# A change to a kernel

A Trainium2 kernel in Tile for eight cores. Each change is traced through the code before it is run; then its result is given, and at the end why.

## The inputs

From the reference program:

~~~python
D_MODEL = 2048
BATCH = 1
SEQ = 512
DEPTH = 1
HEAD_DIM = 128
N_Q_HEADS = 8
N_KV_HEADS = 2
Q_GROUP = N_Q_HEADS // N_KV_HEADS
ATTN_W = N_Q_HEADS * HEAD_DIM
KV_W = N_KV_HEADS * HEAD_DIM
Q_BLOCK = 128
ROPE_AXIS_DIM = HEAD_DIM // 2
ROPE_THETA = 10000.0
GRID_W = 64
CONV_W = D_MODEL // 2
CONV_K = 3
OFF_Q = 0
OFF_K = OFF_Q + ATTN_W
OFF_V = OFF_K + KV_W
OFF_CH = OFF_V + KV_W
OFF_CB = OFF_CH + CONV_W
OFF_CC = OFF_CB + CONV_W
OFF_GA = OFF_CC + CONV_W
OFF_GC = OFF_GA + D_MODEL
W_IN = OFF_GC + D_MODEL
PEER_HEADS = 8
PEER_N_KEYS = 128
PEER_N_EXPERTS = PEER_N_KEYS * PEER_N_KEYS
PEER_DK = 256
PEER_HALF = PEER_DK // 2
PEER_TOPK = 16
PEER_CHUNK = 128
PLE_DIM = 256
EPS = 1e-6
kernel_name = 'hybrid_gqa_shortconv_peer_encoder_block'
_drawn_inputs = setup_float32
def setup_float32(seed: int = 0) -> dict:
    key = jax.random.key(0)
    ks = jax.random.split(key, 20)
    f32 = jnp.float32
    nrm = lambda k, shape, s: jax.random.normal(k, shape, f32) * s
    gain = lambda k, shape: 1.0 + 0.05 * jax.random.normal(k, shape, f32)
    return {
        'x': nrm(ks[0], (BATCH, SEQ, D_MODEL), 1.0),
        'p': nrm(ks[1], (DEPTH, BATCH, SEQ, PLE_DIM), 1.0),
        'g_mix': gain(ks[2], (DEPTH, D_MODEL)),
        'w_in': nrm(ks[3], (DEPTH, D_MODEL, W_IN), D_MODEL ** -0.5),
        'g_q': gain(ks[4], (DEPTH, HEAD_DIM)),
        'g_k': gain(ks[5], (DEPTH, HEAD_DIM)),
        'conv_w': nrm(ks[6], (DEPTH, CONV_K, CONV_W), CONV_K ** -0.5),
        'w_attn_out': nrm(ks[7], (DEPTH, ATTN_W, D_MODEL), ATTN_W ** -0.5),
        'w_conv_out': nrm(ks[8], (DEPTH, CONV_W, D_MODEL), CONV_W ** -0.5),
        'w_out': nrm(ks[9], (DEPTH, D_MODEL, D_MODEL), D_MODEL ** -0.5),
        'g_ffn': gain(ks[10], (DEPTH, D_MODEL)),
        'w_peer_q': nrm(ks[11], (DEPTH, D_MODEL, PEER_HEADS * PEER_DK), D_MODEL ** -0.5),
        'peer_sub_keys': nrm(ks[12], (DEPTH, PEER_HEADS, 2, PEER_N_KEYS, PEER_HALF), PEER_HALF ** -0.5),
        'peer_u': nrm(ks[13], (DEPTH, PEER_N_EXPERTS, D_MODEL), D_MODEL ** -0.5),
        'peer_v': nrm(ks[14], (DEPTH, PEER_N_EXPERTS, D_MODEL), PEER_HEADS ** -0.5),
        'g_ple': gain(ks[15], (DEPTH, D_MODEL)),
        'w_ple': nrm(ks[16], (DEPTH, PLE_DIM, D_MODEL), PLE_DIM ** -0.5),
        'w_ple_gate': nrm(ks[17], (DEPTH, D_MODEL, D_MODEL), D_MODEL ** -0.5),
    }
def setup_float32(seed=0):
    import zlib
    import numpy as np
    out = dict(_drawn_inputs(seed))
    spreads = {}
    factors = {'g_q': 8.0, 'g_k': 7.56, 'g_ple': 6.606}
    for name, (base, spread) in spreads.items():
        noise = np.random.default_rng([zlib.crc32(name.encode()), seed]).standard_normal(out[name].shape)
        drawn = base * np.exp(spread * noise) if base else spread * noise
        out[name] = __import__('jax').numpy.asarray(drawn.astype(out[name].dtype))
    for name, factor in factors.items():
        out[name] = (out[name] * factor).astype(out[name].dtype)
    return out
def setup_inputs():
    return {k: jnp.asarray(v).astype(jnp.bfloat16) for k, v in setup_float32(0).items()}
~~~

## The kernel

This version passes the check below. Parts that the changes do not touch are left out, as marked.

~~~python
import contextlib
import numpy as np
import concourse.bass as bass
from concourse import mybir
from concourse.libnrt import PhysicalAddress
from concourse.replica_groups import get_dma_mask_from_physical, logical_to_physical_core_id
BF = mybir.dt.bfloat16
FP16 = mybir.dt.float16
F32 = mybir.dt.float32
U32 = mybir.dt.uint32
ALU = mybir.AluOpType
ACTF = mybir.ActivationFunctionType
AX = ("core_a", "core_b", "hbm")
GROUPS = [list(range(8))]
K = 1024
EPS = 1e-6
SEQ, D = 512, 2048
OFF_K, OFF_V, OFF_CH, OFF_CB, OFF_CC, OFF_GA, OFF_GC = 1024, 1280, 1536, 2560, 3584, 4608, 6656
def input_shard_spec():
    return {
        "p": (None, None, AX, None),
        "conv_w": (None, None, AX),
        "w_attn_out": (None, None, AX),
        "w_conv_out": (None, None, AX),
        "w_out": (None, AX, None),
        "w_peer_q": (None, None, AX),
        "peer_sub_keys": (None, AX, None, None, None),
        "peer_u": (None, AX, None),
        "peer_v": (None, AX, None),
    }
def _tables():
    inv = 10000.0 ** (-np.arange(0, 64, 2, dtype=np.float32) / 64.0)
    p = np.arange(128)
    row = np.stack([2 * i + p // 64 for i in range(4)], 1).astype(np.float32)
    ang = np.concatenate(
        [(row[:, :, None] * inv[None, None, :]).reshape(128, 128), (p % 64).astype(np.float32)[:, None] * inv[None, :]], 1
    )
    return np.concatenate([np.cos(ang), np.sin(ang)], axis=1).astype(np.float32)
def kernel(tc, ins, outs):
    nc = tc.nc
    out = outs[0]
    eye = np.concatenate([np.eye(128), np.tile(np.arange(128), (128, 1))], axis=1).astype(np.float16)
    eye_d = nc.inline_tensor(eye, name="eye")
    tab_d = nc.inline_tensor(_tables(), name="tables")
    tk = _tables().reshape(128, 2, 160)
# ... lines 46 to 59 left out
    own = nc.sync.snap(pid * 128)
    own2 = nc.sync.snap(pid * 256)
    tok = nc.sync.snap(pid * 64)
    st = contextlib.ExitStack()
    with st:
        st.enter_context(tc.manual_schedule(engines={mybir.EngineType.PE, mybir.EngineType.SP}))
        mem = st.enter_context(tc.tile_pool(name="mem", bufs=1))
        psp = st.enter_context(tc.tile_pool(name="psp", bufs=8, space=bass.MemoryType.PSUM))
        def T(name, shape, dt, off):
            return mem.tile(shape, dt, name=name, offset=int(off))
        nps = [0]
        def P(dt=F32):
            nps[0] += 1
            n = 512 if dt == F32 else 1024
            return psp.tile([128, n], dt, name=f"ps{nps[0]}", tag="bank")
        B0 = 192 * K
        c16 = T("c16", [128, 256], FP16, 98 * K)
        tabs = T("tabs", [128, 320], F32, 96 * K)
        identb = T("identb", [128, 128], BF, B0)
        halfb = T("halfb", [128, 128], BF, B0 + 512)
        iota = T("iota", [128, 128], FP16, B0 + 768)
        onesb = T("onesb", [128, 128], BF, B0 + 1024)
        identf2 = T("identf2", [128, 128], F32, B0 + 1536)
        gv = T("gv", [128, 64], F32, B0 + 2048)
        keysT = T("keysT", [128, 2, 128], F32, B0 + 2304)
        xoT = T("xoT", [128, 16, 64], BF, B0 + 3328)
        x1 = T("x1", [128, 16, 64], F32, B0 + 5376)
        small = B0 + 9472
        epst = T("epst", [128, 1], F32, small + 800)
        nc.gpsimd.memset(epst[:], EPS)
        mhalf = T("mhalf", [128, 1], F32, small + 768)
        nc.gpsimd.memset(mhalf[:], -0.5)
        def rsqrt(dst, src, shape):
            nc.gpsimd.tensor_tensor(out=dst, in0=src, in1=mhalf[:].to_broadcast(shape), op=ALU.pow)
        gr = T("gr", [64, 128], BF, small)
        nc.vector.memset(gr[:], 0.0)
        warm = T("warm", [128, 1], F32, small + 928)
        nc.scalar.activation(out=warm[:], in_=epst[:], func=ACTF.Sqrt)
        xts = []
        for i in range(4):
            t = T(f"x{i}", [128, D], BF, 40 * K + 4 * K * i)
            nc.sync.dma_start(out=t[:], in_=ins["x"][0, 128 * i : 128 * (i + 1), :])
            xts.append(t)
            if i == 0:
                nc.sync.dma_start(out=c16[:], in_=eye_d[:, :])
            if i == 1:
                for k, nm in enumerate(("g_mix", "g_ffn", "g_ple")):
                    nc.sync.dma_start(out=gr[16 * k : 16 * k + 16, :], in_=ins[nm][0].rearrange("(a b) -> a b", b=128))
                nc.sync.dma_start(out=gr[50:53, :], in_=ins["conv_w"][0])
        w_in = ins["w_in"][0].rearrange("(k p) n -> p k n", p=128)
        def load_w(name, off, cols, base):
            t = T(name, [128, 16, cols], BF, base)
            nc.sync.dma_start(out=t[:], in_=w_in[:, :, bass.ds(off, cols)])
            return t
        wga = load_w("wga", own2 + OFF_GA, 256, 24 * K)
        gqb = T("gqb", [128, 2, 128], BF, 101 * K)
        nc.sync.dma_start(out=gqb[:, 0, :], in_=ins["g_q"][0:1, :].to_broadcast([128, 128]))
        nc.sync.dma_start(out=gqb[:, 1, :], in_=ins["g_k"][0:1, :].to_broadcast([128, 128]))
        wkv = T("wkv", [128, 16, 256], BF, 0)
        for c, off in enumerate((kvo + OFF_K, kvo + OFF_V)):
            nc.sync.dma_start(out=wkv[:, :, 128 * c : 128 * (c + 1)], in_=w_in[:, :, bass.ds(off, 128)])
            if c == 0:
                tabk = T("tabk", [128, 128], F32, 109 * K)
                nc.sync.dma_start(out=tabk[:], in_=tabk_d[bass.ds(ktile, 1)].rearrange("a p f -> p (a f)"))
                nc.sync.dma_start(out=tabs[:], in_=tab_d[:, :])
        wq = load_w("wq", own, 128, 8 * K)
        wch = load_w("wch", own + OFF_CH, 128, 12 * K)
        wcc = load_w("wcc", own + OFF_CC, 128, 16 * K)
        wcb = load_w("wcb", own + OFF_CB, 128, 20 * K)
        nc.vector.memset(onesb[:], 1.0)
        identh = c16[:, 0:128]
        nc.gpsimd.tensor_copy(identb[:], identh)
        nc.gpsimd.tensor_copy(iota[:], c16[:, 128:256])
        gps = P(BF)
        nc.tensor.transpose(gps[:, 0:64], gr[:], identb[0:64, 0:64])
        identh2 = T("identh", [128, 128], FP16, B0 + 256)
        nc.gpsimd.tensor_copy(identh2[:], identh)
        nc.gpsimd.tensor_copy(identf2[:], identh)
        nc.gpsimd.tensor_scalar(out=halfb[:], in0=identh, scalar1=0.5, scalar2=None, op0=ALU.mult)
        gqk = T("gqk", [128, 2, 128], F32, 99 * K)
        gqs = T("gqs", [128, 2, 128], F32, 100 * K)
        nc.gpsimd.tensor_copy(gqk[:], gqb[:])
        gh = gqk[:].rearrange("p n (a h j) -> p (n a) h j", a=2, h=2)
        gsh = gqs[:].rearrange("p n (a h j) -> p (n a) h j", a=2, h=2)
        nc.gpsimd.tensor_scalar(out=gsh[:, :, 0, :], in0=gh[:, :, 1, :], scalar1=-1.0, scalar2=None, op0=ALU.mult)
        nc.gpsimd.tensor_copy(gsh[:, :, 1, :], gh[:, :, 0, :])
        ra = T("ra", [128, 4, 128], F32, 104 * K)
        rb = T("rb", [128, 4, 128], F32, 106 * K)
        rka = T("rka", [128, 1, 128], F32, 108 * K)
        rkb = T("rkb", [128, 1, 128], F32, 108 * K + 512)
        for dst, tb, g4, n, lo, nt in (
            (rka, tabk, gqk, 1, 0, 1), (rkb, tabk, gqs, 1, 64, 1), (ra, tabs, gqk, 0, 0, 4), (rb, tabs, gqs, 0, 160, 4),
        ):
            d5 = dst[:].rearrange("p i (a h j) -> p i a h j", a=2, h=2)
            g5 = g4[:, n, :].rearrange("p (a h j) -> p a h j", a=2, h=2)
            crow = tb[:, lo : lo + 32 * nt].rearrange("p (i j) -> p i j", j=32)
            ccol = tb[:, lo + 32 * nt : lo + 32 * nt + 32]
            for h in range(2):
                nc.gpsimd.tensor_tensor(
                    out=d5[:, :, 0, h, :], in0=crow, in1=g5[:, 0, h, :].unsqueeze(1).to_broadcast([128, nt, 32]),
                    op=ALU.mult,
                )
                nc.gpsimd.tensor_tensor(
                    out=d5[:, :, 1, h, :], in0=ccol.unsqueeze(1).to_broadcast([128, nt, 32]),
                    in1=g5[:, 1, h, :].unsqueeze(1).to_broadcast([128, nt, 32]), op=ALU.mult,
                )
        ssq = T("ssq", [128, 4, 2], F32, small + 256)
        rst = T("rst", [128, 4], F32, small + 288)
        hps = [P(FP16) for _ in range(8)]
        xns = [T(f"xn{i}", [128, D], FP16, 128 * K + 4 * K * i) for i in range(4)]
        def square(i):
            ca = 1152 if i == 3 else 1472
            nc.scalar.activation(out=xns[i][:, 0:ca], in_=xts[i][:, 0:ca], func=ACTF.Square, accum_out=ssq[:, i, 0:1])
            nc.vector.scalar_tensor_tensor(
                out=xns[i][:, ca:D], in0=xts[i][:, ca:D], scalar=1.0, in1=xts[i][:, ca:D], op0=ALU.mult, op1=ALU.mult,
                accum_out=ssq[:, i, 1:2],
            )
        def norm_stat(i):
            nc.vector.tensor_tensor(out=ssq[:, i, 0:1], in0=ssq[:, i, 0:1], in1=ssq[:, i, 1:2], op=ALU.add)
            nc.scalar.activation(
                out=ssq[:, i, 0:1], in_=ssq[:, i, 0:1], func=ACTF.Sqrt, scale=1.0 / D, bias=epst[:]
            )
        def norm_mult(i):
            nc.vector.reciprocal(rst[:, i : i + 1], ssq[:, i, 0:1])
            for cs in (slice(0, 1024), slice(1024, D)) if i == 3 else (slice(0, D),):
                nc.vector.tensor_scalar(
                    out=xns[i][:, cs], in0=xts[i][:, cs], scalar1=rst[:, i : i + 1], scalar2=None, op0=ALU.mult
                )
        def x_transposes(i):
            for dt in range(16):
                o = 256 * (dt % 4) + 128 * (i % 2)
                nc.tensor.transpose(
                    hps[4 * (i // 2) + dt // 4][:, o : o + 128], xns[i][:, 128 * dt : 128 * (dt + 1)], c16[:, 0:128]
                )
        hT = T("hT", [128, 16, 512], FP16, 144 * K)
        def h_evac(hf, on_act):
            for dt in range(16):
                o = 256 * (dt % 4)
                src = hps[4 * hf + dt // 4][:, o : o + 256]
                dst = hT[:, dt, 256 * hf : 256 * hf + 256]
                if dt in on_act:
                    nc.scalar.activation(out=dst, in_=src, func=ACTF.Copy, scale=gv[:, dt : dt + 1])
                else:
                    nc.vector.tensor_scalar(out=dst, in0=src, scalar1=gv[:, dt : dt + 1], scalar2=None, op0=ALU.mult)
        def zhalf(ps, w, c0, hf):
            for dt in range(16):
                nc.tensor.matmul(
                    ps[:, 256 * hf : 256 * hf + 256], lhsT=w[:, dt, c0 : c0 + 128],
                    rhs=hT[:, dt, 256 * hf : 256 * hf + 256], start=(hf == 0 and dt == 0), stop=(dt == 15),
                    skip_group_check=True,
                )
        square(0)
        norm_stat(0)
        square(1)
        norm_mult(0)
        x_transposes(0)
        nc.vector.tensor_copy(gv[:], gps[:, 0:64])
        norm_stat(1)
        square(2)
        norm_mult(1)
        x_transposes(1)
        norm_stat(2)
        square(3)
        norm_mult(2)
        h_evac(0, (1, 3, 5, 7, 9, 11, 13, 15))
        gap = [P(), P()]
        zhalf(gap[0], wga, 0, 0)
        x_transposes(2)
        norm_stat(3)
        norm_mult(3)
        x_transposes(3)
        zhalf(gap[1], wga, 128, 0)
        h_evac(1, (1, 3, 6, 8, 11, 13))
        zhalf(gap[0], wga, 0, 1)
        zhalf(gap[1], wga, 128, 1)
        identh = identh2
        def zcol(w, c0=0):
            ps = P()
            for dt in range(16):
                nc.tensor.matmul(
                    ps[:], lhsT=w[:, dt, c0 : c0 + 128], rhs=hT[:, dt, :], start=(dt == 0), stop=(dt == 15)
                )
            return ps
        def gate_tanh(nm, pss, off):
            res = []
            for ct, ps in enumerate(pss):
                sg = T(f"sg{nm}{ct}", [128, 512], F32, off + 2 * K * ct)
                nc.scalar.activation(out=sg[:], in_=ps[:], func=ACTF.Tanh, scale=0.5)
                res.append(sg)
            return res
        def evac(i, dst, src):
            if i % 2 == 0:
                nc.scalar.copy(dst, src)
            else:
                nc.vector.tensor_copy(dst, src)
        u_in = ins["peer_u"][0].rearrange("(i j) d -> i j d", j=128)
        UN = [40, 44, 24, 28]
        un, uT = [], []
        def load_un(e):
            t = T(f"un{e}", [128, D], BF, UN[e] * K)
            nc.sync.dma_start(out=t[:], in_=u_in[e])
            un.append(t)
        def transpose_un():
            e = len(uT)
            ut = T(f"uT{e}", [128, 16, 128], BF, 64 * K + 4 * K * e)
            for hh in range(2):
                ps = P(BF)
                for j in range(8):
                    dt = 8 * hh + j
                    nc.tensor.transpose(ps[:, 128 * j : 128 * (j + 1)], un[e][:, 128 * dt : 128 * (dt + 1)], identb[:])
                evac(0 if e else hh, ut[:, 8 * hh : 8 * hh + 8, :].rearrange("p a b -> p (a b)"), ps[:])
            uT.append(ut)
        qq = T("qq", [128, 4, 128], FP16, 116 * K)
        qkT = T("qkT", [128, 2, 512], FP16, 114 * K)
        qst = T("qst", [128, 5, 2], F32, small + 832)
        kvs = T("kvs", [128, 256], BF, 101 * K + 512)
        kva = T("kva", [128, 8, 256], BF, 160 * K)
        def norm_rope(ps, n, s0, sq, qn, t1, t2, a_tab, b_tab, dst):
            for k in range(n):
                nc.scalar.activation(
                    out=sq[:, k, :], in_=ps[:, 128 * k : 128 * k + 128], func=ACTF.Square,
                    accum_out=qst[:, s0 + k, 0:1],
                )
            nc.scalar.activation(
                out=qst[:, s0 : s0 + n, 0], in_=qst[:, s0 : s0 + n, 0], func=ACTF.Sqrt, scale=1.0 / 128.0, bias=epst[:]
            )
            nc.vector.reciprocal(qst[:, s0 : s0 + n, 1], qst[:, s0 : s0 + n, 0])
            for k in range(n):
                nc.vector.tensor_scalar(
                    out=qn[:, k, :], in0=ps[:, 128 * k : 128 * k + 128], scalar1=qst[:, s0 + k, 1:2], scalar2=None,
                    op0=ALU.mult,
                )
            nc.gpsimd.tensor_tensor(out=t1[:], in0=qn[:], in1=a_tab, op=ALU.mult)
            qnh = qn[:].rearrange("p n (a h j) -> p (n a) h j", a=2, h=2)
            t2h = t2[:].rearrange("p n (a h j) -> p (n a) h j", a=2, h=2)
            rbh = b_tab.rearrange("p n (a h j) -> p (n a) h j", a=2, h=2)
            for h in range(2):
                nc.vector.tensor_tensor(
                    out=t2h[:, :, h, :], in0=qnh[:, :, 1 - h, :], in1=rbh[:, :, h, :], op=ALU.mult
                )
            nc.vector.tensor_tensor(out=dst, in0=t1[:], in1=t2[:], op=ALU.add)
        kvp = P()
        for dt in range(16):
            nc.tensor.matmul(
                kvp[:, 0:256], lhsT=hT[:, dt, bass.ds(ptok, 128)], rhs=wkv[:, dt, :], start=(dt == 0), stop=(dt == 15)
            )
        nc.scalar.copy(kvs[:, 128:256], kvp[:, 128:256])
        norm_rope(
            kvp, 1, 4, T("ksq", [128, 1, 128], F32, 119 * K), T("kn", [128, 1, 128], F32, 119 * K + 512),
            T("kt1", [128, 1, 128], F32, 117 * K), T("kt2", [128, 1, 128], F32, 117 * K + 512), rka[:], rkb[:],
            kvs[:, 0:128].bitcast(FP16).unsqueeze(1),
        )
        with tc.collective(replica_groups=GROUPS, shared_outs=[kva[:]], sems=1) as cc:
            inc = cc.remote_dma_broadcast_einops(kva[:], kvs[:], remote_sem=cc.sems[0], repeat="R p f -> S p R f")
            cc.wait_inc(cc.sems[0], inc, acquire=[kva[:]])
        wgc = T("wgc", [128, 16, 256], BF, 32 * K)
        nc.gpsimd.tensor_copy(wgc[0:1, 0, 0:1], kvs[0:1, 0:1])
        nc.sync.dma_start(out=wgc[:], in_=w_in[:, :, bass.ds(own2 + OFF_GC, 256)])
        wao = T("wao", [128, 8, 256], BF, 56 * K)
        nc.sync.dma_start(out=wao[:], in_=ins["w_attn_out"][0].rearrange("(k p) n -> p k n", p=128))
        wco = T("wco", [128, 8, 256], BF, 60 * K)
        nc.sync.dma_start(out=wco[:], in_=ins["w_conv_out"][0].rearrange("(k p) n -> p k n", p=128))
        wo = T("wo", [128, 2, D], BF, 176 * K)
        nc.sync.dma_start(out=wo[:], in_=ins["w_out"][0].rearrange("(k p) n -> p k n", p=128))
        wpq = T("wpq", [128, 16, 256], BF, 184 * K)
        nc.sync.dma_start(out=wpq[:], in_=ins["w_peer_q"][0].rearrange("(k p) n -> p k n", p=128))
        keysn = T("keysn", [128, 2, 128], BF, 174 * K + 64)
        nc.sync.dma_start(out=keysn[:], in_=ins["peer_sub_keys"][0, 0].rearrange("a n c -> n a c"))
        xo = T("xo", [64, D], BF, 168 * K)
        nc.sync.dma_start(out=xo[:], in_=ins["x"][0, bass.ds(tok, 64), :])
        for hh in range(2):
            ps = P()
            for k in range(2):
                i = 2 * hh + k
                for dt in range(16):
                    nc.tensor.matmul(
                        ps[:, 128 * k : 128 * k + 128], lhsT=hT[:, dt, 128 * i : 128 * (i + 1)], rhs=wq[:, dt, :],
                        start=(k == 0 and dt == 0), stop=(dt == 15), skip_group_check=True,
                    )
            norm_rope(
                ps, 2, 2 * hh, T(f"sqk{hh}", [128, 2, 128], F32, 112 * K), T(f"qn{hh}", [128, 2, 128], F32, 113 * K),
                T(f"qt1{hh}", [128, 2, 128], F32, 118 * K), T(f"qt2{hh}", [128, 2, 128], F32, 102 * K),
                ra[:, 2 * hh : 2 * hh + 2, :], rb[:, 2 * hh : 2 * hh + 2, :], qq[:, 2 * hh : 2 * hh + 2, :],
            )
        sga = gate_tanh("a", gap, 120 * K)
        load_un(0)
        scale = float(128.0**-0.5)
        chs = T("chs", [128, 512], F32, 50 * K)
        cu = T("cu", [128, 520], F32, 172 * K)
        acc = T("acc", [128, 512], F32, 52 * K)
        cvT = T("cvT", [128, 512], BF, 49 * K)
        oT = T("oT", [128, 512], BF, 48 * K)
        nc.vector.memset(cu[:, 0:1], 0.0)
        nc.vector.memset(cu[:, 513:514], 0.0)
        pes = []
        def softmax(i):
            sp = P()
            nc.tensor.matmul(sp[:], lhsT=qkT[:, 0, 128 * i : 128 * (i + 1)], rhs=qkT[:, 1, :], start=True, stop=True)
            mx = T(f"mx{i}", [128, 4], F32, small + 320 + 32 * i)
            nc.vector.tensor_reduce(out=mx[:, 0:1], in_=sp[:], axis=mybir.AxisListType.X, op=ALU.max)
            nc.vector.tensor_scalar(out=mx[:, 1:2], in0=mx[:, 0:1], scalar1=-scale, scalar2=None, op0=ALU.mult)
            pe = T(f"pe{i}", [128, 512], FP16, 108 * K + K * i)
            nc.scalar.activation(
                out=pe[:], in_=sp[:], func=ACTF.Exp, bias=mx[:, 1:2], scale=scale, accum_out=mx[:, 2:3]
            )
            nc.vector.reciprocal(mx[:, 3:4], mx[:, 2:3])
            nc.vector.tensor_scalar(out=pe[:], in0=pe[:], scalar1=mx[:, 3:4], scalar2=None, op0=ALU.mult)
            pes.append(pe)
        def p_transpose(i):
            tp = P(FP16)
            for s in range(4):
                nc.tensor.transpose(tp[:, 128 * s : 128 * (s + 1)], pes[i][:, 128 * s : 128 * (s + 1)], identh[:])
            pT = T(f"pT{i}", [128, 4, 128], FP16, 104 * K + K * i)
            nc.vector.tensor_copy(pT[:].rearrange("p a b -> p (a b)"), tp[:, 0:512])
            return pT
        def o_part(i, pT):
            ops = P()
            for s in range(4):
                nc.tensor.matmul(ops[:, 0:128], lhsT=kva[:, bass.ds(pslot[s], 1), 128:256].rearrange("p a f -> p (a f)"), rhs=pT[:, s, :], start=(s == 0), stop=(s == 3))
            nc.scalar.copy(oT[:, 128 * i : 128 * (i + 1)], ops[:, 0:128])
        nc.scalar.copy(chs[:], zcol(wch)[:])
        for n in range(2):
            tp = P(FP16)
            for i in range(4):
                src = (
                    qq[:, i, :]
                    if n == 0
                    else kva[:, bass.ds(pslot[i], 1), 0:128].rearrange("p a f -> p (a f)").bitcast(FP16)
                )
                nc.tensor.transpose(tp[:, 128 * i : 128 * (i + 1)], src, identh[:])
            nc.vector.tensor_copy(qkT[:, n, :], tp[:, 0:512])
        ccp = P()
        for dt in range(16):
            if dt == 4:
                softmax(0)
            if dt == 8:
                softmax(1)
            nc.tensor.matmul(ccp[:], lhsT=wcc[:, dt, :], rhs=hT[:, dt, :], start=(dt == 0), stop=(dt == 15))
        softmax(2)
        softmax(3)
        nc.vector.tensor_tensor(out=cu[:, 1:513], in0=ccp[:], in1=chs[:], op=ALU.mult)
        nc.gpsimd.tensor_scalar(out=acc[:], in0=cu[:, 0:512], scalar1=gv[:, 50:51], scalar2=None, op0=ALU.mult)
        cbp = P()
        pts = []
        for dt in range(16):
            if dt in (2, 6, 10, 14):
                pts.append(p_transpose(dt // 4))
            nc.tensor.matmul(cbp[:], lhsT=wcb[:, dt, :], rhs=hT[:, dt, :], start=(dt == 0), stop=(dt == 15))
        for sc_ in (1, 2):
            nc.vector.scalar_tensor_tensor(
                out=acc[:], in0=cu[:, sc_ : sc_ + 512], scalar=gv[:, 50 + sc_ : 51 + sc_], in1=acc[:],
                op0=ALU.mult, op1=ALU.add,
            )
        for i in range(4):
            o_part(i, pts[i])
        nc.vector.tensor_tensor(out=cvT[:], in0=cbp[:], in1=acc[:], op=ALU.mult)
        cva = T("cva", [128, 8, 512], BF, 136 * K)
        oa = T("oa", [128, 8, 512], BF, 128 * K)
        with tc.collective(replica_groups=GROUPS, shared_outs=[cva[:], oa[:]], sems=2) as cc:
# ... lines 419 to 421 left out
            cc.wait_inc(cc.sems[1], inc, acquire=[oa[:]])
        sgc = gate_tanh("c", [zcol(wgc, 0), zcol(wgc, 128)], 124 * K)
        wpl = T("wpl", [128, 2, D], BF, 0)
        nc.gpsimd.tensor_copy(wpl[0:1, 0, 0:1], oT[0:1, 0:1])
        nc.sync.dma_start(out=wpl[:], in_=ins["w_ple"][0].rearrange("(k p) n -> p k n", p=128))
        po = T("po", [64, 256], BF, 8 * K)
        nc.sync.dma_start(out=po[:], in_=ins["p"][0, 0])
        NPE = 4
        for e in range(1, NPE):
# ... lines 431 to 439 left out
        ms, mt2 = [], []
        for ct in range(2):
            yc = P()
            for r in range(8):
                nc.tensor.matmul(
                    yc[:], lhsT=wco[:, r, 128 * ct : 128 * (ct + 1)], rhs=cva[:, r, :], start=(r == 0), stop=(r == 7)
                )
            t2 = T(f"mt2{ct}", [128, 512], F32, 112 * K + 2 * K * ct)
            nc.vector.scalar_tensor_tensor(
                out=t2[:], in0=sgc[ct][:], scalar=1.0, in1=yc[:], op0=ALU.add, op1=ALU.mult
            )
            mt2.append(t2)
        for ct in range(2):
            ya = P()
            for r in range(8):
                nc.tensor.matmul(
                    ya[:], lhsT=wao[:, r, 128 * ct : 128 * (ct + 1)], rhs=oa[:, r, :], start=(r == 0), stop=(r == 7)
                )
            t1 = T(f"mt1{ct}", [128, 512], F32, 108 * K + 2 * K * ct)
            nc.vector.scalar_tensor_tensor(
                out=t1[:], in0=sga[ct][:], scalar=1.0, in1=ya[:], op0=ALU.add, op1=ALU.mult
            )
            m = T(f"m{ct}", [128, 512], BF, 116 * K + K * ct)
            nc.vector.tensor_tensor(out=m[:], in0=t1[:], in1=mt2[ct][:], op=ALU.add)
            ms.append(m)
        transpose_un()
        WG = [(0, 4), (4, 4), (8, 4), (12, 2), (14, 2)]
        s2 = [T(f"s2_{g}", [128, 8, n, 64], BF, 144 * K + K * d0) for g, (d0, n) in enumerate(WG)]
        r2 = [T(f"r2_{g}", [128, 8, 64 * n], BF, 128 * K + K * d0) for g, (d0, n) in enumerate(WG)]
        x1g = T("x1g", [128, 16, 64], F32, 32 * K)
        sq1 = T("sq1", [128, 16, 64], BF, 36 * K)
        ple = T("ple", [128, 2, 512], F32, small + 2560)
        def ple_transposes():
            ptp = P(BF)
            for k in range(2):
                nc.tensor.transpose(ptp[:, 64 * k : 64 * (k + 1)], po[:, 128 * k : 128 * (k + 1)], identb[0:64, 0:64])
            pT2 = T("pT2", [128, 2, 64], BF, 8 * K + 512)
            nc.vector.tensor_copy(pT2[:].rearrange("p a b -> p (a b)"), ptp[:, 0:128])
            return pT2
        def ple_product(pT2, h):
            ps = P()
            for k in range(2):
                for q in range(4):
                    nc.tensor.matmul(
                        ps[32 * q : 32 * q + 32, :], lhsT=pT2[:, k, 32 * h : 32 * h + 32],
                        rhs=wpl[:, k, 512 * q : 512 * q + 512], start=(k == 0), stop=(k == 1), skip_group_check=True,
                    )
            nc.scalar.activation(out=ple[:, h, :], in_=ps[:], func=ACTF.Copy, scale=0.5)
        with tc.collective(replica_groups=GROUPS, shared_outs=[r[:] for r in r2], sems=len(WG)) as cc:
            for g, (d0, n) in enumerate(WG):
                for j in range(n):
                    dt = d0 + j
                    ps = P()
                    for ct in range(2):
                        nc.tensor.matmul(
                            ps[:], lhsT=wo[:, ct, 128 * dt : 128 * (dt + 1)], rhs=ms[ct][:], start=(ct == 0), stop=(ct == 1)
                        )
                    evac(j, s2[g][:, :, j, :], ps[:].rearrange("p (s t) -> p s t", t=64))
# ... lines 498 to 503 left out
            def x1_sum(g):
# ... lines 505 to 509 left out
                nc.tensor.matmul(
                    ps[:, 0:w], lhsT=identb[:], rhs=xoT[:, d0 : d0 + n, :].rearrange("p a t -> p (a t)"),
                    start=False, stop=True,
                )
                gs = slice(d0, d0 + n)
                nc.scalar.activation(out=sq1[:, gs, :].rearrange("p a t -> p (a t)"), in_=ps[:, 0:w], func=ACTF.Square)
                nc.vector.tensor_tensor(
                    out=x1g[:, gs, :], in0=ps[:, 0:w].rearrange("p (a t) -> p a t", t=64),
                    in1=gv[:, 16 + d0 : 16 + d0 + n].unsqueeze(2).to_broadcast([128, n, 64]), op=ALU.mult,
                )
                nc.vector.tensor_copy(x1[:, gs, :].rearrange("p a t -> p (a t)"), ps[:, 0:w])
            def x1_squares(g):
                d0, n = WG[g]
                for dt in range(d0, d0 + n):
                    nc.tensor.matmul(ssp[:, 0:64], lhsT=onesb[:], rhs=sq1[:, dt, :], start=(dt == 0), stop=(dt == 15))
            pT2 = ple_transposes()
            x1_sum(0)
            nc.scalar.activation(out=warm[:], in_=sq1[:, 0, 0:1], func=ACTF.Sqrt)
            x1_sum(1)
            ple_product(pT2, 0)
# ... lines 530 to 537 left out
            x1_squares(4)
        rs1 = T("rs1", [128, 64], F32, small + 512)
        nc.scalar.activation(out=rs1[:], in_=ssp[:, 0:64], func=ACTF.Sqrt, scale=1.0 / D, bias=epst[:])
        nc.vector.reciprocal(rs1[:], rs1[:])
        h2o = T("h2o", [128, 16, 64], FP16, 54 * K)
        for k in range(4):
            ks = slice(4 * k, 4 * k + 4)
            nc.vector.tensor_tensor(
                out=h2o[:, ks, :], in0=x1g[:, ks, :], in1=rs1[:].unsqueeze(1).to_broadcast([128, 4, 64]), op=ALU.mult
            )
        h2 = [T(f"h2_{k}", [128, 8, 256], FP16, 144 * K + 4 * K * k) for k in range(4)]
        with tc.collective(replica_groups=GROUPS, shared_outs=[h[:] for h in h2], sems=4) as cc:
            for k in range(4):
# ... lines 551 to 557 left out
        def h2k(dt):
            return h2[dt // 4][:, :, 64 * (dt % 4) : 64 * (dt % 4) + 64]
        for e in range(NPE, 16):
            ut = T(f"uT{e}", [128, 16, 128], BF, 64 * K + 4 * K * e)
            nc.sync.dma_start_transpose(out=ut[:], in_=u_in[e])
            uT.append(ut)
        pqs = T("pqs", [128, 2, 512], F32, 172 * K)
        pqp = [P(), P()]
# ... lines 566 to 574 left out
        def u_tile():
            e = len(hid)
            hd = T(f"hid{e}", [128, 512], BF, 176 * K + K * e)
            ps = P()
            for dt in range(16):
                nc.tensor.matmul(ps[:], lhsT=uT[e][:, dt, :], rhs=h2k(dt), start=(dt == 0), stop=(dt == 15))
            nc.scalar.activation(out=hd[:], in_=ps[:], func=ACTF.Gelu)
            hid.append(hd)
        u_tile()
        sc = T("sc", [128, 4, 2, 128], F32, 160 * K)
        sc2 = T("sc2", [128, 4, 2, 128], F32, 164 * K)
        for i in range(4):
            ps = P()
            for a in range(2):
                nc.tensor.matmul(
                    ps[:, 128 * a : 128 * (a + 1)], lhsT=pqs[:, a, 128 * i : 128 * (i + 1)], rhs=keysT[:, a, :],
                    start=(a == 0), stop=True, skip_group_check=True,
                )
            nc.scalar.copy(sc[:, i, :, :].rearrange("p a b -> p (a b)"), ps[:, 0:256])
        for e in range(1, 4):
            u_tile()
        iota8 = T("iota8", [128, 128, 8], FP16, 76 * K)
        nc.gpsimd.tensor_copy(iota8[:], iota[:].unsqueeze(2).to_broadcast([128, 128, 8]))
        for e in range(4, 7):
            u_tile()
        NEG = -3.0e38
# ... lines 601 to 615 left out
        for i in range(4):
            nc.vector.tensor_tensor(
                out=cand[:, i, :].rearrange("p (a b) -> p a b", b=16),
                in0=sv[:, i, 0, :].unsqueeze(2).to_broadcast([128, 16, 16]),
                in1=sv[:, i, 1, :].unsqueeze(1).to_broadcast([128, 16, 16]), op=ALU.add,
            )
            nc.vector.max(tv[:, i, 0:8], cand[:, i, :])
# ... lines 623 to 625 left out
            nc.vector.max_index(tp[:, i, 8:16], tv[:, i, 8:16], cand2[:, i, :])
        pk = T("pk", [128, 4, 3, 16], FP16, 170 * K)
        tau = T("tau", [128, 2, 4, 16], U32, 170 * K + 512)
        taf = T("taf", [128, 2, 4, 16], F32, 171 * K)
        nc.vector.tensor_scalar(out=tau[:, 0], in0=tp[:], scalar1=4, scalar2=None, op0=ALU.logical_shift_right)
        nc.vector.tensor_scalar(out=tau[:, 1], in0=tp[:], scalar1=15, scalar2=None, op0=ALU.bitwise_and)
        nc.vector.tensor_copy(taf[:].rearrange("p a b c -> p (a b c)"), tau[:].rearrange("p a b c -> p (a b c)"))
        eq = T("eq", [128, 4, 16, 16], F32, 136 * K)
        for a in range(2):
# ... lines 635 to 639 left out
            nc.vector.tensor_tensor(
                out=eq[:], in0=eq[:], in1=sif[:, :, a, :].unsqueeze(2).to_broadcast([128, 4, 16, 16]), op=ALU.mult
            )
            with nc.allow_low_precision("integers below 128 are exact in fp16"):
                nc.vector.tensor_reduce(out=pk[:, :, a, :], in_=eq[:], axis=mybir.AxisListType.X, op=ALU.add)
        ex = T("ex", [128, 4, 16], F32, 171 * K + 512)
        es = T("es", [128, 8], F32, 171 * K + 768)
        nc.vector.tensor_tensor(
            out=ex[:], in0=tv[:], in1=tv[:, :, 0:1].to_broadcast([128, 4, 16]), op=ALU.subtract
        )
        nc.scalar.activation(out=ex[:], in_=ex[:], func=ACTF.Exp)
        nc.vector.tensor_reduce(out=es[:, 0:4], in_=ex[:], axis=mybir.AxisListType.X, op=ALU.add)
        nc.vector.reciprocal(es[:, 4:8], es[:, 0:4])
        nc.vector.tensor_tensor(
            out=pk[:, :, 2, :], in0=ex[:], in1=es[:, 4:8].unsqueeze(2).to_broadcast([128, 4, 16]), op=ALU.mult
        )
        kp = P(FP16)
        for i in range(4):
            nc.tensor.transpose(
                kp[0:48, 128 * i : 128 * (i + 1)], pk[:, i].rearrange("p a b -> p (a b)"), identh[:]
            )
        pkT = T("pkT", [48, 512], FP16, small + 1024)
        nc.vector.tensor_copy(pkT[:], kp[0:48, 0:512])
        dpool = st.enter_context(tc.tile_pool(name="dpk", bufs=1, space=bass.MemoryType.DRAM))
        pkd = dpool.tile([3, 8, 16, 64], FP16, name="pkd")
        it = T("it", [128, 3, 64], FP16, small + 2048)
        mark = T("mark", [1, 16], FP16, small + 960)
        nc.vector.tensor_copy(mark[:], pk[0:1, 0, 0, :])
# ... lines 668 to 730 left out
        VG = [[(0, 4), (4, 4), (8, 4), (12, 4)], [(0, 4), (4, 4), (8, 4), (12, 2), (14, 2)]]
# ... lines 732 to 803 left out
        def gate_logits(h, g):
# ... lines 805 to 813 left out
            for dt in range(d0, d0 + n):
                for q in range(4):
# ... lines 816 to 819 left out
                    )
        def x2_transposes(h, xp, ks):
            for k in ks:
                nc.tensor.transpose(
                    xp[:, 128 * k : 128 * k + 128], x2[h][:, k].rearrange("p q t -> p (q t)"), identf2[:]
                )
            nc.scalar.copy(xnf[h][:, 128 * ks[0] : 128 * ks[-1] + 128], xp[:, 128 * ks[0] : 128 * ks[-1] + 128])
# ... lines 827 to 852 left out
        def store_half(h):
            w = 512 // NC7[h]
            with tc.If(pid == 0):
                for c in range(NC7[h]):
                    for q in range(4):
                        nc.sync.dma_start(
                            out=ov[h, q][:, :, w * c : w * c + w], in_=fa[h][c][32 * q : 32 * q + 32, :, :]
                        )
        def e6(h, gs):
            return tc.collective(replica_groups=GROUPS, shared_outs=[r6[h][g][:] for g in gs], sems=len(gs))
# ... lines 863 to 900 left out
~~~

## The check

Each version is built for the chip and then run in the instruction-level simulator with its race detector on. The run must end, and the outputs must be finite and agree with the reference within bounds. A version can fail by a data race, a semaphore race, a deadlock, NaN or inf, wrong values, a read of memory that it has not written, or a refusal by the build. The simulator fills memory that was never written with NaN and refuses most reads of bytes that still belong to an earlier tile. Tile gives a tile its slot at its first write; tiles of one tag take their slots in the order in which the code first writes them, while other ready work may be reordered; a deadlock over slots is found when the kernel is built.

## Change 1, to the kernel above

~~~diff
--- before.py
+++ after.py
@@ -95,23 +95,27 @@
         nc.vector.memset(gr[:], 0.0)
         warm = T("warm", [128, 1], F32, small + 928)
         nc.scalar.activation(out=warm[:], in_=epst[:], func=ACTF.Sqrt)
-        xts = []
-        for i in range(4):
-            t = T(f"x{i}", [128, D], BF, 40 * K + 4 * K * i)
-            nc.sync.dma_start(out=t[:], in_=ins["x"][0, 128 * i : 128 * (i + 1), :])
-            xts.append(t)
-            if i == 0:
-                nc.sync.dma_start(out=c16[:], in_=eye_d[:, :])
-            if i == 1:
-                for k, nm in enumerate(("g_mix", "g_ffn", "g_ple")):
-                    nc.sync.dma_start(out=gr[16 * k : 16 * k + 16, :], in_=ins[nm][0].rearrange("(a b) -> a b", b=128))
-                nc.sync.dma_start(out=gr[50:53, :], in_=ins["conv_w"][0])
+        nc.sync.dma_start(out=c16[:], in_=eye_d[:, :])
+        for k, nm in enumerate(("g_mix", "g_ffn", "g_ple")):
+            nc.sync.dma_start(out=gr[16 * k : 16 * k + 16, :], in_=ins[nm][0].rearrange("(a b) -> a b", b=128))
+        nc.sync.dma_start(out=gr[50:53, :], in_=ins["conv_w"][0])
+        xT = T("xT", [128, 16, 512], BF, 128 * K)
+        def load_xT(q):
+            nc.sync.dma_start_transpose(out=xT[:, 4 * q : 4 * q + 4, :], in_=ins["x"][0, :, 512 * q : 512 * q + 512])
         w_in = ins["w_in"][0].rearrange("(k p) n -> p k n", p=128)
         def load_w(name, off, cols, base):
             t = T(name, [128, 16, cols], BF, base)
             nc.sync.dma_start(out=t[:], in_=w_in[:, :, bass.ds(off, cols)])
             return t
-        wga = load_w("wga", own2 + OFF_GA, 256, 24 * K)
+        wga = T("wga", [128, 16, 256], BF, 24 * K)
+        def load_wga(hf):
+            ks = slice(8 * hf, 8 * hf + 8)
+            nc.sync.dma_start(out=wga[:, ks, :], in_=w_in[:, ks, bass.ds(own2 + OFF_GA, 256)])
+        load_xT(0)
+        load_wga(0)
+        for q in range(1, 4):
+            load_xT(q)
+        load_wga(1)
         gqb = T("gqb", [128, 2, 128], BF, 101 * K)
         nc.sync.dma_start(out=gqb[:, 0, :], in_=ins["g_q"][0:1, :].to_broadcast([128, 128]))
         nc.sync.dma_start(out=gqb[:, 1, :], in_=ins["g_k"][0:1, :].to_broadcast([128, 128]))
@@ -163,75 +167,58 @@
                     out=d5[:, :, 1, h, :], in0=ccol.unsqueeze(1).to_broadcast([128, nt, 32]),
                     in1=g5[:, 1, h, :].unsqueeze(1).to_broadcast([128, nt, 32]), op=ALU.mult,
                 )
-        ssq = T("ssq", [128, 4, 2], F32, small + 256)
-        rst = T("rst", [128, 4], F32, small + 288)
-        hps = [P(FP16) for _ in range(8)]
-        xns = [T(f"xn{i}", [128, D], FP16, 128 * K + 4 * K * i) for i in range(4)]
-        def square(i):
-            ca = 1152 if i == 3 else 1472
-            nc.scalar.activation(out=xns[i][:, 0:ca], in_=xts[i][:, 0:ca], func=ACTF.Square, accum_out=ssq[:, i, 0:1])
-            nc.vector.scalar_tensor_tensor(
-                out=xns[i][:, ca:D], in0=xts[i][:, ca:D], scalar=1.0, in1=xts[i][:, ca:D], op0=ALU.mult, op1=ALU.mult,
-                accum_out=ssq[:, i, 1:2],
-            )
-        def norm_stat(i):
-            nc.vector.tensor_tensor(out=ssq[:, i, 0:1], in0=ssq[:, i, 0:1], in1=ssq[:, i, 1:2], op=ALU.add)
-            nc.scalar.activation(
-                out=ssq[:, i, 0:1], in_=ssq[:, i, 0:1], func=ACTF.Sqrt, scale=1.0 / D, bias=epst[:]
-            )
-        def norm_mult(i):
-            nc.vector.reciprocal(rst[:, i : i + 1], ssq[:, i, 0:1])
-            for cs in (slice(0, 1024), slice(1024, D)) if i == 3 else (slice(0, D),):
+        sqx = T("sqx", [128, 16, 512], BF, 40 * K)
+        wgah = T("wgah", [128, 16, 256], FP16, 32 * K)
+        rx = T("rx", [128, 512], F32, 56 * K)
+        rx16 = T("rx16", [128, 512], FP16, 58 * K)
+        hT = T("hT", [128, 16, 512], FP16, 144 * K)
+        nc.vector.tensor_copy(gv[:], gps[:, 0:64])
+        ssx = P()
+        gap = [P(), P()]
+        def gate_weights(ks):
+            for dt in ks:
                 nc.vector.tensor_scalar(
-                    out=xns[i][:, cs], in0=xts[i][:, cs], scalar1=rst[:, i : i + 1], scalar2=None, op0=ALU.mult
-                )
-        def x_transposes(i):
-            for dt in range(16):
-                o = 256 * (dt % 4) + 128 * (i % 2)
-                nc.tensor.transpose(
-                    hps[4 * (i // 2) + dt // 4][:, o : o + 128], xns[i][:, 128 * dt : 128 * (dt + 1)], c16[:, 0:128]
-                )
-        hT = T("hT", [128, 16, 512], FP16, 144 * K)
-        def h_evac(hf, on_act):
-            for dt in range(16):
-                o = 256 * (dt % 4)
-                src = hps[4 * hf + dt // 4][:, o : o + 256]
-                dst = hT[:, dt, 256 * hf : 256 * hf + 256]
-                if dt in on_act:
-                    nc.scalar.activation(out=dst, in_=src, func=ACTF.Copy, scale=gv[:, dt : dt + 1])
-                else:
-                    nc.vector.tensor_scalar(out=dst, in0=src, scalar1=gv[:, dt : dt + 1], scalar2=None, op0=ALU.mult)
-        def zhalf(ps, w, c0, hf):
-            for dt in range(16):
-                nc.tensor.matmul(
-                    ps[:, 256 * hf : 256 * hf + 256], lhsT=w[:, dt, c0 : c0 + 128],
-                    rhs=hT[:, dt, 256 * hf : 256 * hf + 256], start=(hf == 0 and dt == 0), stop=(dt == 15),
-                    skip_group_check=True,
-                )
-        square(0)
-        norm_stat(0)
-        square(1)
-        norm_mult(0)
-        x_transposes(0)
-        nc.vector.tensor_copy(gv[:], gps[:, 0:64])
-        norm_stat(1)
-        square(2)
-        norm_mult(1)
-        x_transposes(1)
-        norm_stat(2)
-        square(3)
-        norm_mult(2)
-        h_evac(0, (1, 3, 5, 7, 9, 11, 13, 15))
-        gap = [P(), P()]
-        zhalf(gap[0], wga, 0, 0)
-        x_transposes(2)
-        norm_stat(3)
-        norm_mult(3)
-        x_transposes(3)
-        zhalf(gap[1], wga, 128, 0)
-        h_evac(1, (1, 3, 6, 8, 11, 13))
-        zhalf(gap[0], wga, 0, 1)
-        zhalf(gap[1], wga, 128, 1)
+                    out=wgah[:, dt, :], in0=wga[:, dt, :], scalar1=gv[:, dt : dt + 1], scalar2=None, op0=ALU.mult
+                )
+        def squares(q):
+            a, b = slice(4 * q, 4 * q + 2), slice(4 * q + 2, 4 * q + 4)
+            nc.scalar.activation(out=sqx[:, a, :], in_=xT[:, a, :], func=ACTF.Square)
+            nc.vector.tensor_tensor(out=sqx[:, b, :], in0=xT[:, b, :], in1=xT[:, b, :], op=ALU.mult)
+        def square_sums(q):
+            for dt in range(4 * q, 4 * q + 4):
+                nc.tensor.matmul(ssx[:], lhsT=onesb[:], rhs=sqx[:, dt, :], start=(dt == 0), stop=(dt == 15))
+        def gate_product(q):
+            for dt in range(4 * q, 4 * q + 4):
+                for ct in range(2):
+                    nc.tensor.matmul(
+                        gap[ct][:], lhsT=wgah[:, dt, 128 * ct : 128 * ct + 128], rhs=xT[:, dt, :],
+                        start=(dt == 0), stop=(dt == 15),
+                    )
+        squares(0)
+        square_sums(0)
+        gate_weights(range(0, 8))
+        gate_product(0)
+        squares(1)
+        gate_product(1)
+        square_sums(1)
+        squares(2)
+        square_sums(2)
+        squares(3)
+        square_sums(3)
+        nc.scalar.activation(out=rx[:], in_=ssx[:], func=ACTF.Sqrt, scale=1.0 / D, bias=epst[:])
+        nc.vector.reciprocal(rx[:], rx[:])
+        nc.vector.tensor_copy(rx16[:], rx[:])
+        gate_weights(range(8, 16))
+        gate_product(2)
+        gate_product(3)
+        for dt in range(16):
+            nc.vector.tensor_tensor(out=hT[:, dt, :], in0=xT[:, dt, :], in1=rx16[:], op=ALU.mult)
+            if dt % 2 == 0:
+                nc.vector.tensor_scalar(
+                    out=hT[:, dt, :], in0=hT[:, dt, :], scalar1=gv[:, dt : dt + 1], scalar2=None, op0=ALU.mult
+                )
+            else:
+                nc.scalar.activation(out=hT[:, dt, :], in_=hT[:, dt, :], func=ACTF.Copy, scale=gv[:, dt : dt + 1])
         identh = identh2
         def zcol(w, c0=0):
             ps = P()
@@ -341,7 +328,12 @@
                 T(f"qt1{hh}", [128, 2, 128], F32, 118 * K), T(f"qt2{hh}", [128, 2, 128], F32, 102 * K),
                 ra[:, 2 * hh : 2 * hh + 2, :], rb[:, 2 * hh : 2 * hh + 2, :], qq[:, 2 * hh : 2 * hh + 2, :],
             )
-        sga = gate_tanh("a", gap, 120 * K)
+        sga = []
+        for ct in range(2):
+            t = T(f"gas{ct}", [128, 512], F32, 120 * K + 2 * K * ct)
+            nc.vector.tensor_tensor(out=t[:], in0=gap[ct][:], in1=rx[:], op=ALU.mult)
+            nc.scalar.activation(out=t[:], in_=t[:], func=ACTF.Tanh, scale=0.5)
+            sga.append(t)
         load_un(0)
         scale = float(128.0**-0.5)
         chs = T("chs", [128, 512], F32, 50 * K)
~~~

### Trace

1. Hunks in order.
 - Hunk 1: the four x tiles at 40K–56K go. c16, gr and conv_w loads move first. xT [128,16,512] BF sits at 128K–144K, filled by four transposing DMAs. wga (24K–32K) is loaded in two halves.
 - Hunk 2: ssq, rst, hps, xns and their helpers go. New: sqx 40K–56K, wgah 32K–40K, rx 56K–58K, rx16 58K–59K, and bank ssx.
 - Hunk 3: gate_tanh("a") becomes gap times rx, then Tanh, in gas0 and gas1 at 120K and 122K.

2. Transposing loads. For q=0 the source is `x[0, :, 0:512]`, 512 by 512, and the destination is xT[:, 0:4, :], 128 by 4 by 512: 262144 elements on each side. For q=3 the slots are 12..15 and the columns 1536..2047. The kept call `dma_start_transpose(out=ut[:], in_=u_in[e])` maps 128 by 2048 to [128,16,128], and its later use contracts uT[e][:, dt, :] with d on partitions. So out[p,k,r] = in[r,128k+p], and xT[p,4q+k,r] = x[r,512q+128k+p]. The Trainium skill's DMA page asks for 2-byte elements, an SBUF destination, a multiple of 16 partitions and 32-byte alignment. bf16, 128 partitions and a 4096-byte offset per q meet this. A limit of the builder on 512 source rows is not visible; the skill states none.

3. Could two transposes corrupt each other? The skill's DMA page warns of transposes on different streams. All four are issued by `nc.sync`, as are the later uT ones, so there is one stream. The remote-write hang needs transposes in flight on a core that is also sending in a cycle. This core's first send of data carries kvs, which comes from hT through kvp; hT comes from all of xT, so the four transposes have landed before it.

4. First readers. gv is copied from gps after the transpose of gr; gr has its memset and its DMAs in front. onesb is memset before square_sums. wga[:, 0:8] is written by load_wga(0) before gate_weights(range(0, 8)), and slots 8..15 by load_wga(1) before gate_weights(range(8, 16)). sqx: squares(0) writes slots 0–1 on ScalarE and 2–3 on VectorE, and square_sums(0) reads 0..3; q=3 covers 12..15. No slot is read unwritten.

5. PSUM groups. ssx runs q=0,1,2,3: start at dt=0, stop at dt=15. gap[0] and gap[1] run q=0, 1, then 2 and 3, with one start and one stop each. The three are separate full-bank tiles of 512 fp32, so one group's start clears nothing of another's. Order on the tensor engine: sums 0, gate 0, gate 1, sums 1, sums 2, sums 3, gate 2, gate 3. Gate 1 needs wgah 4..7, given by range(0, 8); gate 2 needs 8..11, given by the second call. This closes.

6. Banks of tag "bank": gps, ssx, gap0, gap1, kvp, q0, q1, zcol(wch) make eight; the ninth, the q transpose target, takes the slot of gps, whose last reader is the gv copy. gap is freed by the VectorE product with rx, which needs no later bank. No slot cycle appears.

7. Operands. The gate matmul mixes fp16 wgah with bf16 xT; both are 16-bit, and the removed zhalf mixed bf16 weights with fp16 hT. square_sums is bf16 by bf16. The gas product has one PSUM input, gap, and one SBUF input, rx, within the PSUM page's limit of one PSUM tensor. All two-input VectorE operations start at partition 0, so the quadrant hang does not arise. rx is reciprocated in place elementwise.

8. Arithmetic. With onesb as stationary, every output partition holds the sum over all 2048 features of x² for each token. `scale=1.0 / D, bias=epst[:]`, Sqrt and reciprocal give the per-token factor along the free axis. hT = x·rx16·g. gap = Σ w·g·x, times rx, is the gate logit, and Tanh with 0.5 matches the removed gate_tanh. Bf16 squares average over 2048 terms, and fp16 rx16 adds at most about 2^-11 per token. q and k are normalised afterwards, so that per-token error nearly cancels there. wgah values near 0.02 are normal fp16 numbers.

9. Address reuse. sqx at 40K–56K is last read by square_sums(3), ahead of un0 at 40K and chs, acc, cvT and oT at 48K–54K. wgah is last read by gate_product(3), ahead of the wgc write at 32K. xT is last read in the hT loop, ahead of oa and cva at 128K–144K, the same span the xn tiles held. gas0 and gas1 start at 120K, where kn (119K+512, 512 bytes) ends.

10. rx against wao. `wao = T("wao", [128, 8, 256], BF, 56 * K)` spans 56K–60K, and its DMA stands before `nc.vector.tensor_tensor(out=t[:], in0=gap[ct][:], in1=rx[:], op=ALU.mult)`. Does the DMA destroy rx first? A tile's release depends on all its accessors, the late product included, and wao gets its bytes at its first write. The DMA therefore has to wait for both products.

11. Does that wait form a cycle? SP is in code order, so wco, wo, wpq, keysn, xo and un0 queue behind wao. The products need gap (wgah, xT), rx, and gas at free bytes. VectorE work in front of them is the q norm_rope: wq, hT, ra and rb, all loaded before wao. The q matmuls and kvp need nothing behind wao, and neither does kvs, which the kva exchange sends. Every predecessor can finish, so SP is delayed and then goes on. The remaining doubt is whether offset tiles are held by release in this out-of-order case.

12. In-place hT. For dt=0 VectorE writes then rescales slot 0; for dt=1 ScalarE rescales what VectorE wrote; dt=15 is likewise ScalarE. These are tracked dependencies on one tile, with readers kvp, q and zcol later in code.

13. Removed names xts, xns, ssq, rst, hps and zhalf have no printed later use. The left-out functions do not decide anything here.

14. Forecast: a pass is the likelier outcome. The riskiest access is the late read of rx under wao; rx's release, which depends on `in1=rx[:]`, holds the wao DMA back without a cycle. Second is the wider transpose, whose shape agrees with the kept call.

Verdict before the run: it passes the check (chance of passing: 68 in 100).

### Result

The version passed the check.

## Why change 1 passed

A near version deadlocked:

~~~text
concourse.bass_interp.DeadlockException: Deadlock detected!
Tile sga0_458 (needed by I-459, InstActivation from kernel.py::234) is waiting for a slot of tag 'offset=122880 bytes=2048 bufs=1 align_bytes=32' of pool 'mem' (bufs=1); all of that tag's slots are held by gas0_454.
Tile sga1_460 (needed by I-461, InstActivation from kernel.py::234) is waiting for a slot of tag 'offset=124928 bytes=2048 bufs=1 align_bytes=32' of pool 'mem' (bufs=1); all of that tag's slots are held by gas1_456.
If the tiles on a line above must be live at the same time, raise bufs= for their tag or give some of them another tag.
[cut]
~~~

From that version to this one:

~~~diff
--- before.py
+++ after.py
@@ -329,10 +329,10 @@
                 ra[:, 2 * hh : 2 * hh + 2, :], rb[:, 2 * hh : 2 * hh + 2, :], qq[:, 2 * hh : 2 * hh + 2, :],
             )
-        gas = []
+        sga = []
         for ct in range(2):
             t = T(f"gas{ct}", [128, 512], F32, 120 * K + 2 * K * ct)
             nc.vector.tensor_tensor(out=t[:], in0=gap[ct][:], in1=rx[:], op=ALU.mult)
-            gas.append(t)
-        sga = gate_tanh("a", gas, 120 * K)
+            nc.scalar.activation(out=t[:], in_=t[:], func=ACTF.Tanh, scale=0.5)
+            sga.append(t)
         load_un(0)
         scale = float(128.0**-0.5)
~~~

The place that could most easily have broken is the pair of slots at 120K and 122K. Each gas tile is written by `nc.vector.tensor_tensor(out=t[:], in0=gap[ct][:], in1=rx[:], op=ALU.mult)` and must stay alive until its Tanh has read it. The line that keeps this right is `nc.scalar.activation(out=t[:], in_=t[:], func=ACTF.Tanh, scale=0.5)`: it writes back into the same tile, so no second tile asks for those bytes.

The near version called `gate_tanh("a", gas, 120 * K)`, which makes `sga0` and `sga1` at `off + 2 * K * ct`. That is 122880 and 124928 bytes, exactly where gas0 and gas1 sit. The message says I-459 needs `sga0_458` while `gas0_454` holds the slot, and I-461 needs `sga1_460` while `gas1_456` holds its slot. Each activation reads the gas tile that must be released before its output can get a slot, so it waits on itself.

The deciding rule, shown by the message, is that such a slot has `bufs=1` and stays held while the old tile still has a reader to run. In the kernel before the change, `gate_tanh("a", gap, 120 * K)` read PSUM banks, so nothing at 120K was both source and destination.

On a chip. No chip run of this version is shown, and a pass in the simulator leaves that open.

The trace in hindsight. The forecast was right, but only partly for the deciding reason. Steps 10 and 11 applied the release rule to rx under wao; at 120K, step 9 only compared the gas tiles with kn, and step 1 noted the new Tanh without testing its in-place form.

Step 9's "gas0 and gas1 start at 120K" is false for gas1: 120K + 2K is 122K. Step 11's "all loaded before wao" is false for hT, ra and rb, which are computed; wq alone of the four is loaded.

The pass settles, for this checker, step 2's doubt about 512 source rows. Step 11's doubt about release is settled by the message for tiles of equal offset and equal size, since the tag it prints names both. The tiles rx and wao share the offset 56K but not the size (2K against 4K bytes a partition); Tile holds such overlapping tiles in order too, so the first write of wao waits for the last use of rx, and the pass agrees. Step 13's last sentence rested on left-out lines.

To carry over. When a change inserts a stage between a producer and a helper that allocates at a fixed offset, check whether the helper's output takes the bytes of its own input tile; with one slot, a new tile there waits for the reader that is writing it.
